# A change to a kernel

A Trainium2 kernel in raw Bass. Each change is traced through the code before it is run; then its result is given, and at the end why.

## The inputs

From the reference program:

~~~python
D_MODEL = 1024
BATCH = 1
SEQ = 256
DEPTH = 2
GRID_W = 64
CTX_LEN = 256
N_BRANCH = 3
BRANCH_W = 1024
Q_BLOCK = 128
EPS = 1e-6
ROPE_BASE = 10000.0
NEG_INF = -1e30
MLA_HEADS = 8
MLA_NOPE = 64
MLA_ROPE = 32
MLA_V = 128
MLA_Q_RANK = 384
MLA_KV_RANK = 256
DIFF_HEADS = 8
DIFF_HD = 64
DIFF_V = 2 * DIFF_HD
SWA_HEADS = 16
SWA_KV_HEADS = 4
SWA_GROUP = SWA_HEADS // SWA_KV_HEADS
SWA_HD = 64
WINDOW = 128
IN_SPLITS = (MLA_Q_RANK, MLA_KV_RANK, MLA_ROPE,
             DIFF_HEADS * 2 * DIFF_HD, DIFF_HEADS * 2 * DIFF_HD, DIFF_HEADS * DIFF_V,
             SWA_HEADS * SWA_HD, SWA_KV_HEADS * SWA_HD, SWA_KV_HEADS * SWA_HD,
             N_BRANCH * BRANCH_W, N_BRANCH * D_MODEL)
D_IN = sum(IN_SPLITS)
DEPTH_2 = 4
N_MIXERS = 3
CHUNK = 128
A_WIDTH = 2 * D_MODEL
A_GROUPS = 8
A_GROUP_DIM = A_WIDTH // A_GROUPS
HEAD_DIM = 128
B_HEADS = D_MODEL // HEAD_DIM
B_PATTERNS = ((128, 1), (512, 4), (2048, 16))
N_B_GROUPS = len(B_PATTERNS)
B_WIDTH = B_HEADS * HEAD_DIM
def setup_inputs(seed=0):
    out = dict(first_inputs(seed))
    for name, value in second_inputs(seed + 1).items():
        if name != "x":
            out[name + "_2"] = value
    return out
def setup_inputs(seed=0):
    import zlib
    import numpy as np
    out = dict(_drawn_inputs(seed))
    spreads = {}
    factors = {'b_mod': 3.304,
     'norm_g': 3.666,
     'mla_q_norm': 8.0,
     'mla_kv_norm': 8.0,
     'diff_subln': 6.383,
     'swa_sink': 8.0,
     'b_q_gain_2': 5.345,
     'b_k_gain_2': 6.35}
    for name, (base, spread) in spreads.items():
        noise = np.random.default_rng([zlib.crc32(name.encode()), seed]).standard_normal(out[name].shape)
        drawn = base * np.exp(spread * noise) if base else spread * noise
        out[name] = __import__('jax').numpy.asarray(drawn.astype(out[name].dtype))
    for name, factor in factors.items():
        out[name] = (out[name] * factor).astype(out[name].dtype)
    return out
~~~

## The kernel

This version passes the check below. Parts that the changes do not touch are left out, as marked.

~~~python
import math
from contextlib import ExitStack
import concourse.bass as bass
import numpy as np
from concourse import mybir
F32 = mybir.dt.float32
F32R = mybir.dt.float32r
ALU = mybir.AluOpType
ACT = mybir.ActivationFunctionType
AX_X = mybir.AxisListType.X
P = 128
D = 1024
KD = D // P
CTX_TILES = (0, 1)
LAT_TILES = (2, 3)
ALL_TILES = CTX_TILES + LAT_TILES
EPS = 1e-6
NEG = -1e30
QR, KVR, ROT, NOPE, MV, MH = 384, 256, 32, 64, 128, 8
# ... lines 20 to 22 left out
OFF_QC, OFF_KV, OFF_DQ, OFF_DK, OFF_DV = 0, 384, 672, 1696, 2720
# ... lines 24 to 29 left out
PART_SLOTS = 4
# ... lines 31 to 64 left out
    def up(self, name, key=None):
        self.count[name] = self.count.get(name, 0) + 1
        self.seen[name, key] = (name, self.count[name])
        return self.sem(name), 1
    def same(self, name, key, other):
        self.seen[name, key] = (other, self.count[other])
    def emptying(self, name, key, job):
        self.seen[name, key] = ("emptied", job)
    def at(self, name, key=None):
        if not self.known:
            return self.sem(name), 1
        other, value = self.known[name, key]
        if other == "emptied":
            return self.emptied(value)
        return self.sem(other), value
# ... lines 80 to 85 left out
    def filled(self, key):
        b, n = self.bank(key)
        return self.sem(f"bank{b}_filled"), n
    def emptied(self, key):
        b, n = self.bank(key)
        return self.sem(f"bank{b}_emptied"), n
    def empties(self, key):
        return self.sem(f"bank{self.bank(key)[0]}_emptied"), 1
class Unit:
    def __init__(self, kind, key, tiles, left, src, rows, col, width, **more):
        self.kind, self.key, self.tiles, self.left, self.width = kind, key, tiles, left, width
        kt = rows // P
        self.chunks = [(src, k, min(KT, kt - k), col, width) for k in range(0, kt, KT)]
        self.kt = kt
        self.more = more
        self.at = []
        self.riders = []
        self.pfirst = self.plast = None
def plan():
    steps, chunks, to_split = [], [], []
    def modulation_unit(l, j):
        return Unit("mod", ("mod", l, j), (0,), ("cond",), ("w_mod", l), D, 512 * j, 512)
    def gemm(*args, **more):
        return place(Unit(*args, **more))
    riding = [(sums, m) for sums in (modulation_unit(*lj) for lj in SUMMED) for m in range(D // (P * KT))]
    def place(u):
        u.pfirst = len(to_split)
        for n, chunk in enumerate(u.chunks):
            u.at.append(len(chunks))
            if u.kind != "mod":
                to_split.append(len(chunks))
            chunks.append(chunk)
            if u.key in CARRIERS and n % 2:
                sums, m = riding.pop(0)
                sums.at.append(len(chunks))
                u.riders.append((n, sums, m))
                chunks.append(sums.chunks[m])
        u.plast = len(to_split) - 1
        steps.append(("gemm", u, None))
        if u.riders and u.riders[-1][2] == len(u.riders[-1][1].chunks) - 1:
            steps.append(("modulation",) + u.riders[-1][1].key[1:])
        return u
    def with_turn(before):
        n = max(n for n, step in enumerate(steps) if step[0] == "gemm")
        steps[n] = ("gemm", steps[n][1], before)
    steps.append(("condition",))
    steps.append(("norm", 0, ALL_TILES))
    for l in (0, 1):
        qt = ALL_TILES if l == 0 else LAT_TILES
        w_in = ("w_in", l)
        if l == 0:
# ... lines 137 to 143 left out
            steps.append(("split_h", (2, 3)))
            place(modulation_unit(0, 3))
# ... lines 146 to 156 stand in the diff
        pend = []
        for j in range(4):
            gemm("mla_kv", ("ukv", l, j), ("keys", "ctx", "lat"), ("ckv", l), ("mla_w_ukv", l), KVR, 384 * j, 384,
# ... lines 160 to 197 left out
        for name, col, tiles in (("dq", OFF_DQ, qt), ("dk", OFF_DK, ALL_TILES)):
# ... lines 199 to 227 left out
        for j in range(2):
# ... lines 229 to 235 stand in the diff
        steps.append(("turn_h2", i, 1))
# ... lines 237 to 282 left out
                gemm("add", ("x2", i, q), LAT_TILES, ("by",), ("b_w_out_2", j), D, 512 * q, 512, j=q, by_tile=q == 0)
# ... lines 284 to 309 left out
    return CTX_TILES if t in CTX_TILES else ALL_TILES
# ... lines 311 to 314 left out
def program(nc, dram, out, known):
    ctx = ExitStack()
    with ctx:
        S = Signals(nc, ctx, known)
        steps, chunks, to_split = plan()
        units = [s[1] for s in steps if s[0] == "gemm"]
        top = [(nc.sbuf_base + 63) // 64 * 64]
        def place(name, shape, dt=F32, at=None):
            size = 4 * int(np.prod(shape[1:]))
            where = top[0] if at is None else at
            if at is None:
                top[0] += (size + 31) // 32 * 32
            return nc.alloc_sbuf_tensor_at(name, shape, dt, offset=where)
        X_AT = top[0]
        X = place("x", [P, 4, D])
        H_AT = top[0]
        HH = place("h_high", [P, KD, 512], F32R)
        HL = place("h_low", [P, KD, 512], F32R)
        RAW = place("w_raw", [P, RAW_SLOTS, KT, 512])
        WH_AT = top[0]
        WH = place("w_high_part", [P, PART_SLOTS, KT, 512], F32R)
        WL = place("w_low_part", [P, PART_SLOTS, KT, 512], F32R)
        MORE = place("w_raw_more", [P, 2 * PART_SLOTS, KT, 512], at=WH_AT)
        STG = place("stage", [P, 3072])
        PTS = place("probs_turned", [P, 1536])
        MODROW = PTS[:, 1024:1280]
        RT = place("rope_tmp", [P, 512])
        R = top[0]
        K16 = 16384
# ... lines 344 to 346 left out
        KH = place("k_high", [P, 8, 512], F32R, at=R + K16)
# ... lines 348 to 356 left out
        V = place("v", [P, 4, D], at=R + 2 * K16)
# ... lines 358 to 362 left out
        ACC_T = place("acc_turned", [P, KD, 512], at=R + 4 * K16)
        YH = place("y_high", [P, KD, 512], F32R, at=R)
        YL = place("y_low", [P, KD, 512], F32R, at=R + K16)
        MC = place("mla_c", [P, 4, QR + KVR + ROT], at=R + 3 * K16 + 20480)
        CH = place("c_high", [P, 5, 512], F32R, at=R + 3 * K16)
        CL = place("c_low", [P, 5, 512], F32R, at=R + 3 * K16 + 10240)
# ... lines 369 to 378 stand in the diff
        JUNK = place("squares_junk", [P, 2, D], at=R)
        U = place("a_u", [P, 2, 2048], at=R)
        VV = place("a_v", [P, 2, 2048], at=R + K16)
        WIDEH = place("wide_high", [P, 16, 256], F32R, at=R + 2 * K16)
# ... lines 383 to 385 left out
        WST = place("a_ws_turned", [P, 8, P], at=R + 4 * K16 + 12288)
        QTB = place("b_q_turned", [P, NBG, BH, 256], at=R)
        KTB = place("b_k_turned", [P, NBG, BH, 256], at=R + 24576)
# ... lines 389 to 393 left out
        XC = place("c_x", [P, 2, 2048], at=R)
        YC = place("c_y", [P, 2, 2048], at=R + K16)
        MT = place("c_pool_matrix", [P, 4, 384], at=R + 4 * K16)
        IDENT = place("ident", [P, P])
# ... lines 398 to 402 left out
        VCOL = place("vec_cols", [P, NVEC])
        VCOL2 = place("vec2_cols", [P, NVEC2])
        CCOL = place("cond_cols", [P, 2 * KD])
        COND = place("cond", [P, KD, 2])
        SIGC = place("cond_sigmoid", [P, KD, 2])
        UNUSED = place("table_results", [P, 32])
        MODV = place("mod_cols", [P, 2, 24, 2])
        HA = place("h_scale", [P, 2, KD, 2])
# ... lines 411 to 423 left out
        STAT = place("stats", [P, 3, 32])
# ... lines 425 to 428 left out
        banks = [ctx.enter_context(nc.psum_tensor(f"bank{b}", [P, 512], F32)) for b in range(8)]
# ... lines 430 to 434 left out
        def stage(n):
            return STG[:, 512 * (n % 4):512 * (n % 4) + 512]
# ... lines 437 to 441 left out
        def spare(n):
            return STG[:, 2048 + 512 * (n % 2):2560 + 512 * (n % 2)]
        def ps(key):
            return banks[S.bank(key)[0]]
# ... lines 446 to 470 left out
        part_of = {c: n for n, c in enumerate(to_split)}
# ... lines 472 to 493 left out
        def left_high_low(left, k, t):
            if left[0] == "h" and left[1] < 2:
                return HH[:, k, P * t:P * t + P], HL[:, k, P * t:P * t + P]
            c = P * (t - 2)
            if left[0] == "h":
                return HH[:, k, c:c + P], HL[:, k, c:c + P]
            if left[0] == "by":
                return HH[:, k, 256 + c:256 + c + P], HL[:, k, 256 + c:256 + c + P]
            if left[0] == "wide":
                return WIDEH[:, k, c:c + P], WIDEL[:, k, c:c + P]
            if left[0] == "pool":
                return WIDEH[:, 4 * left[1] + k, c:c + P], WIDEL[:, 4 * left[1] + k, c:c + P]
            s = slice(P * t, P * t + P)
            if left[0] == "c":
                return CH[:, k, s], CL[:, k, s]
# ... lines 509 to 515 stand in the diff
        def gated_sum(u, t):
            j = u.more["j"]
# ... lines 518 to 520 left out
        def by_part(part, t, half):
            return part[:, 4 * half:4 * half + 4, 256 + P * (t - 2):256 + P * (t - 2) + P]
# ... lines 523 to 530 stand in the diff
                return S.emptied(("turn", "c", left[1], k))
            if left[0] == "ckv":
                return S.emptied(("turn", "c", left[1], 3 + k))
            if left[0] == "y":
                return S.emptied(("turn", "y", left[1], left[2], k))
            if left[0] == "acc" and left[1] == 0:
                return S.at("acc_split", k)
            if left[0] == "acc":
                return S.emptied(("turn", "acc", left[1], k))
            if left[0] == "by":
                return S.emptied(("turn", "by", t, k // 4))
            if left[0] == "wide":
                return S.emptied(("turn", "wide", left[1], k // 2))
            return S.emptied(("turn", "pool", 2 * left[1] + k // 2))
# ... lines 545 to 553 stand in the diff
            return [(t, h) for t in qt for h in range(HEADS[r])]
        def by_vector(u, n):
            return u.kind == "b_qk" or (n % 2 == 1 and u.kind == "mla_q")
        def parted(u, t):
            l, cols = u.key[1], slice(P * t, P * t + P)
# ... lines 559 to 736 left out
        def _(pe):
# ... lines 738 to 743 left out
            def take(pool, key):
                b = POOL[pool][turns[pool] % len(POOL[pool])]
                turns[pool] += 1
                if uses[b]:
                    pe.wait_ge(*S.nth(f"bank{b}_emptied", uses[b]))
                uses[b] += 1
                S.use_bank(key, b, uses[b])
                return b
            def fills(b):
                return S.up(f"bank{b}_filled")
            def once(event):
                sem, value = event
                if (str(sem), value) not in waited:
                    waited.add((str(sem), value))
                    pe.wait_ge(sem, value)
            def turn_late(n, pieces):
                for piece in pieces:
                    late.append((n, piece))
            def gemm_by_tile(u):
                step = 0
                for t in u.tiles:
                    b = take("wide", (u.key, t))
                    for n, (src, k0, kt, col, width) in enumerate(u.chunks):
# ... lines 767 to 773 left out
                        for kk in range(kt):
                            k = k0 + kk
                            once(left_ready(u.left, k, t))
                            high, low = left_high_low(u.left, k, t)
                            o = banks[b][:, 0:width]
                            wh, wl = WH[:, slot, kk, 0:width], WL[:, slot, kk, 0:width]
                            pe.matmul(o, high, wh, start=(k == 0), stop=False)
                            pe.matmul(o, high, wl, start=False, stop=False)
                            mm = pe.matmul(o, low, wh, start=False, stop=(k == u.kt - 1))
                        if n == len(u.chunks) - 1:
                            mm.then_inc(*fills(b))
                            if t == u.tiles[-1]:
# ... lines 786 to 795 stand in the diff
                    for n in range(len(u.chunks)):
# ... lines 797 to 908 left out
            def turn(key, parts, pool="turn", after=()):
                for event in after:
                    once(S.at(*event))
                b = take(pool, key)
                for src, col in parts:
                    p, m = src.shape
                    mm = pe.transpose(banks[b][0:m, col:col + p], src, IDENT[0:p, 0:p])
                mm.then_inc(*fills(b))
# ... lines 917 to 938 left out
            def sum_up(l, j):
# ... lines 940 to 946 left out
                mm.then_inc(*fills(b))
            def select(l, j, pool):
# ... lines 949 to 951 left out
                for f in range(4):
                    mm = pe.matmul(banks[b][:, 2 * f:2 * f + 2], MODROW[0:98, P * (f % 2):P * (f % 2) + P],
                                   SEL[0:98, f // 2, :], start=True, stop=True)
                mm.then_inc(*fills(b))
            def norm(l, tiles):
                pass
# ... lines 958 to 965 stand in the diff
                turn_late(1 if half else 2, [(("turn", "h2", i, k // 2),
                               [(X[:, t, P * kk:P * kk + P], 256 * (kk - k) + P * (t - 2))
# ... lines 968 to 970 left out
            def mla_norm(l, part, tiles):
                pass
            def turn_c(l, part, tiles):
                turn_late(3 if part == "kv" else 0,
                          [(("turn", "c", l, k), [(MC[:, t, P * k:P * k + P], P * t) for t in tiles], "turn4",
                            [("c_normed", (l, part))]) for k in C_PIECES[part]])
                if part == "kv":
                    rot = slice(QR + KVR - NOPE, QR + KVR + ROT)
                    turn_late(3, [(("turn", "rot", l), [(MC[:, t, rot], P * t) for t in tiles], "turn4",
                                   [("k_rot", l)])])
# ... lines 981 to 1217 left out
            def c_pool(q):
# ... lines 1219 to 1221 left out
                for h in range(2):
                    b = take("turn4", ("turn", "pool", 2 * q + h))
                    for n in range(2):
# ... lines 1225 to 1228 left out
                        mm = pe.matmul(o[:, P:256], XC[:, 1, c:c + P], MT[:, q, 256:384], start=False, stop=True)
                    mm.then_inc(*fills(b))
            def store():
# ... lines 1232 to 1238 stand in the diff
                        turn_acc=turn_acc, b_first=b_first,
# ... lines 1240 to 1245 left out
        def _(act):
# ... lines 1247 to 1259 left out
            def prepare(upto):
                while prepared[0] < min(upto, len(to_split)):
                    n = prepared[0]
                    c = to_split[n]
                    _, _, kt, _, width = chunks[c]
                    raw, landed = landing(c)
                    act.wait_ge(*landed)
                    act.wait_ge(*S.at("w_used", to_split[n - PART_SLOTS] if n >= PART_SLOTS else last_in_part[n]))
                    nc.scalar.activation(WH[:, n % PART_SLOTS, 0:kt, 0:width], raw[:, 0:kt, 0:width],
                                         ACT.Copy).then_inc(*S.up("w_high", c))
                    prepared[0] += 1
            def take_spare():
                n = spares[0]
                spares[0] += 1
                if n >= 2:
                    act.wait_ge(*S.nth("spare_read", n - 1))
                return spare(n)
            def gemm(u, turned):
                if turned and turns_inside(u):
                    prepare(u.plast + PART_SLOTS - 1)
                    turn_qk(turned)
                    turned = None
                if u.kind == "mod":
                    if u.key[2] == 3:
                        prepare(1)
                    take_modulation(u.key)
# ... lines 1286 to 1291 stand in the diff
                    if turned:
                        turn_piece(turned, n)
                if turned:
                    for n in range(len(u.tiles), len(turned.tiles)):
                        turn_piece(turned, n)
                if u.key in before_norm:
                    prepare(u.plast + PART_SLOTS + 1)
                if u.key[0] == "z" and u.key[2:] == (0, 0):
                    load_table(ACT.Exp)
# ... lines 1301 to 1313 left out
            def take_out(u, t):
                w = u.width
                for key in ((u.key, t),):
                    src = ps(key)
                    if u.kind == "update":
                        l, j = u.more["l"], u.more["j"]
                        cols = slice(512 * j, 512 * j + 512)
                        if j == 1 and t == u.tiles[0]:
                            load_table(ACT.Sqrt)
# ... lines 1323 to 1331 stand in the diff
                    if u.kind in ("rope", "swa_k") and t in LAT_TILES:
# ... lines 1333 to 1338 left out
                    if u.kind == "mla_c":
                        off = u.more["off"]
                        nc.scalar.copy(MC[:, t, off:off + w], src[:, 0:w]).then_inc(*S.empties(key))
# ... lines 1342 to 1430 left out
            def norm(l, tiles):
                if l == 0:
# ... lines 1433 to 1436 left out
                    last.then_inc(*S.up("squares", 0))
                for t in tiles if l > 1 else ():
# ... lines 1439 to 1443 left out
                    last = nc.scalar.activation(JUNK[:, t - 2, :], X[:, t, :], ACT.Square, accum_out=STAT[:, 0, t:t + 1])
                if l > 1:
                    last.then_inc(*S.up("squares", l))
# ... lines 1447 to 1474 stand in the diff
                    if k % 4 == 0:
                        act.wait_ge(*S.at("h_affine", (0, k // 4)))
                    dst = take_spare()
                    if k % 4 != 2:
                        act.wait_ge(*S.filled(key))
                        for s in range(2):
                            cols = slice(256 * s, 256 * s + 256)
                            last = nc.scalar.activation(dst[:, cols] if k % 2 else HH[:, k, cols], ps(key)[:, cols],
                                                        ACT.Identity, scale=HA[:, 0, k, s:s + 1],
                                                        bias=MODV[:, 0, k, s:s + 1])
                        if k % 4 == 0:
                            last.then_inc(*S.up("turned_high", key))
# ... lines 1487 to 1532 left out
                    high(("turn", "rot", l), KH[NOPE:MQ, 0, :], ps(("turn", "rot", l))[NOPE:MQ, :])
# ... lines 1534 to 1621 left out
            def turn_y(l, r, qt):
                a = P * qt[0]
                for k in range(KD):
# ... lines 1625 to 1627 left out
                    col = VEC["subln"] + l
                    high(key, YH[:, k, a:512], ps(key)[:, a:512], scale=VCOL[:, col:col + 1] if r == 1 else None)
            def turn_acc(l, qt, half):
                if half == 0:
                    prepare(by_key[("t", l, 2, 1)].pfirst + 1 + PART_SLOTS)
                a = P * qt[0]
                for k in range(4 * half, 4 * half + 4):
# ... lines 1635 to 1641 stand in the diff
                load_table(ACT.Exp)
# ... lines 1643 to 1722 left out
            def store():
                pass
# ... lines 1725 to 1731 stand in the diff
                        turn_acc=turn_acc, b_first=b_first,
# ... lines 1733 to 1738 left out
        def _(dve):
# ... lines 1740 to 1748 left out
            def prepare(upto):
                while prepared[0] < min(upto, len(to_split)):
                    c = to_split[prepared[0]]
                    _, _, kt, _, width = chunks[c]
                    dve.wait_ge(*S.at("w_high", c))
                    s = prepared[0] % PART_SLOTS
                    raw, _ = landing(c)
                    if prepared[0] < PART_SLOTS:
                        dve.wait_ge(*S.at("w_used", last_in_part[PART_SLOTS + prepared[0]]))
                    v.tensor_tensor(WL[:, s, 0:kt, 0:width], raw[:, 0:kt, 0:width],
                                    WH[:, s, 0:kt, 0:width].bitcast(F32), ALU.subtract).then_inc(*S.up("w_low", c))
                    prepared[0] += 1
                    if c in carried:
                        add_modulation(*carried[c])
# ... lines 1763 to 1811 left out
            def gemm(u, turned):
                if turned and turns_inside(u):
                    prepare(u.plast + PART_SLOTS - 1)
# ... lines 1815 to 1820 stand in the diff
                    take_out(u, t)
                    if turned:
                        turn_piece(turned, n)
                if turned:
                    for n in range(len(u.tiles), len(turned.tiles)):
                        turn_piece(turned, n)
                if u.key in before_norm:
                    prepare(u.plast + PART_SLOTS + 1)
            def take_out(u, t):
                for key in ((u.key, t),):
# ... lines 1831 to 1917 left out
                    elif kind == "update":
# ... lines 1919 to 1921 left out
                        dve.wait_ge(*S.emptied(("gate", l, s, j)))
                        if l == 0:
                            dve.wait_ge(S.sem(f"x{t}_back"), 16)
                        v.tensor_tensor(halves(RT[:, :]), halves(src[:, :]), gate(l, s, j),
                                        ALU.mult).then_inc(*S.empties(key))
# ... lines 1927 to 1933 stand in the diff
                        v.tensor_tensor(X[:, t, cols], X[:, t, cols], src[:, :], ALU.add).then_inc(*S.empties(key))
                        S.emptying("x_updated", (2 + u.key[1], t, j), key)
                    elif kind == "a_v":
                        spares[0] += 1
                        dve.wait_ge(*S.emptied(key))
                        v.memset(CC[:, 0, 0:1], 0.0).then_inc(*S.up("spare_read", key))
                        dve.wait_ge(*S.at("spare_read", key))
# ... lines 1941 to 2017 left out
            def modulation(l, j):
# ... lines 2019 to 2030 left out
                for half in range(2) if l == 0 else ():
                    if j == half + 2:
                        a = VEC["norm_g"] + 4 * half
                        g = VCOL[:, a:a + 4].unsqueeze(2).to_broadcast([P, 4, 2])
                        v.scalar_tensor_tensor(out=HA[:, 0, 4 * half:4 * half + 4, :],
                                               in0=MODV[:, 0, KD + 4 * half:KD + 4 * half + 4, :], scalar=1.0, in1=g,
                                               op0=ALU.add, op1=ALU.mult).then_inc(*S.up("h_affine", (0, half)))
                if l and all((l, q) in modulated for q in range(4)) and ("h", l) not in modulated:
                    modulated.add(("h", l))
                    g = VCOL[:, VEC["norm_g"] + KD * l:VEC["norm_g"] + KD * l + KD].unsqueeze(2).to_broadcast([P, KD, 2])
                    v.scalar_tensor_tensor(out=HA[:, l, :, :], in0=MODV[:, l, KD:2 * KD, :], scalar=1.0, in1=g,
                                           op0=ALU.add, op1=ALU.mult).then_inc(*S.up("h_affine", l))
# ... lines 2043 to 2049 stand in the diff
                dve.wait_ge(*S.at("deviation", l))
                link(v.reciprocal(STAT[:, 2, a:b], STAT[:, 1, a:b]))
# ... lines 2052 to 2058 stand in the diff
                            v.tensor_scalar(XN[:, t, cols], X[:, t, cols], STAT[:, 2, t:t + 1], None,
                                            ALU.mult).then_inc(*S.up("normed", (l, t, half)))
                else:
                    if l == 2:
                        ins = v.tensor_tensor(RSTD[:, :], RSTD[:, :], STAT[:, 2, 2:4], ALU.mult)
                    else:
# ... lines 2065 to 2093 stand in the diff
                    dst = spare(spares[0] + k - which[0])
                    if k >= 2:
                        dve.wait_ge(*S.at("spare_read", ("turn", "h", 0, k - 2)))
                    dve.wait_ge(*S.filled(key))
                    if k % 4 == 0:
                        dve.wait_ge(*S.at("turned_high", key))
                    for s in range(2):
                        ins = v.tensor_scalar(dst[:, 256 * s:256 * s + 256], ps(key)[:, 256 * s:256 * s + 256],
                                              HA[:, 0, k, s:s + 1], MODV[:, 0, k, s:s + 1], ALU.mult, ALU.add)
                    ins.then_inc(*S.empties(key))
                if which[0] % 4 == 0:
                    dve.wait_ge(*S.at("h_affine", (0, which[0] // 4)))
# ... lines 2106 to 2284 left out
            def turn_y(l, r, qt):
                a = P * qt[0]
                for k in range(KD):
# ... lines 2288 to 2290 left out
                    col = VEC["subln"] + l
                    low(key, YL[:, k, a:512], ps(key)[:, a:512], YH[:, k, a:512],
                        scale=VCOL[:, col:col + 1] if r == 1 else None)
            def turn_acc(l, qt, half):
# ... lines 2295 to 2297 left out
                for k in range(4 * half, 4 * half + 4):
# ... lines 2299 to 2305 stand in the diff
            def gates(l, kinds):
                pass
# ... lines 2308 to 2433 left out
            def store():
# ... lines 2435 to 2441 stand in the diff
                        turn_acc=turn_acc, b_first=b_first,
# ... lines 2443 to 2495 left out
    _, known = built(None)
    nc, _ = built(known)
    r = _run(nc, [arrays], core_ids=[0])
    return r.results[0]["out_0_dram"]
~~~

## The check

Each version is built for the chip and then run in the instruction-level simulator with its race detector on. The run must end, and the outputs must be finite and agree with the reference within bounds. A version can fail by a data race, a semaphore race, a deadlock, NaN or inf, wrong values, a read of memory that it has not written, or a refusal by the build. The simulator fills memory that was never written with NaN and refuses most reads of bytes that still belong to an earlier tile. The race detector takes semaphore waits and drains, with what follows from them, as order. Queue order serves between TensorE's matmuls and transposes, except in the row-tile case below; on another engine it does not order a compute instruction's write after an earlier compute instruction's read, whatever the distance. It also counts as data races, when nothing orders them, two engines on one PSUM bank and 32-partition quadrant, reads included; two matmuls from different row tiles of one tiling mode into one bank and quadrant; and two Pool instructions in which different Q7 cores both read or both write the same 16 partitions, the cores being counted from each operand's start partition. A wait on an engine's compute instruction covers its earlier compute instructions. Most reads of SBUF or PSUM bytes last written under another tensor's name are refused, padding included.

## Change 1, to the kernel above

~~~diff
--- before.py
+++ after.py
@@ -146,11 +146,7 @@
             steps.append(("modulation", 0, 1))
             steps.append(("modulation", 0, 3))
             steps.append(("split_h", (4, 5, 6, 7)))
-        else:
-            steps.append(("norm", l, ALL_TILES))
-            steps.append(("turn_h", l, 0))
-            steps.append(("turn_h", l, 1))
-        gemm("mla_c", ("kvc", l), ALL_TILES, ("h", l), w_in, D, OFF_KV, KVR + ROT, off=QR)
+        gemm("mla_c", ("kvc", l), ALL_TILES, ("h", l), w_in, D, OFF_KV, KVR + ROT, off=QR, by_side=l == 1)
         steps.append(("mla_norm", l, "kv", ALL_TILES))
         steps.append(("turn_c", l, "kv", ALL_TILES))
         gemm("mla_c", ("qc", l), qt, ("h", l), w_in, D, OFF_QC, QR, off=0)
@@ -229,7 +225,12 @@
             if j and l:
                 steps.append(("mask_spatial", 0))
                 steps.append(("turn_h2", 0, 0))
-            gemm("update", ("o", l, j), qt, ("acc", l), ("w_out", l), D, 512 * j, 512, j=j, l=l)
+            renewing = j == 1 and l == 0
+            if renewing:
+                steps.append(("renew_ctx",))
+            gemm("update", ("o", l, j), qt, ("acc", l), ("w_out", l), D, 512 * j, 512, j=j, l=l, by_tile=renewing)
+            if renewing:
+                steps.append(("renew_lat",))
     for i in range(4):
         kind, j = i % 3, i // 3
         lay = ("h", 2 + i)
@@ -369,10 +370,11 @@
         XN = place("x_normed", [P, 4, D], at=R + 3 * K16)
         G = place("g", [P, 4, D], at=R + 2 * K16)
         G_T = place("g_turned", [P, KD, 512], at=R + 2 * K16)
-        GATE = place("gate", [P, 2, D], at=H_AT)
+        XN1 = place("x_normed_1", [P, 4, D], at=R + K16)
         GATE_LAT = place("gate_lat", [P, KD, 512], at=H_AT)
         SUMS_X = place("mod_sums_by_x", [P, 2, 512], at=X_AT)
         SUMS_V = place("mod_sums_by_v", [P, 2, 512], at=R + 2 * K16 + 3 * K16 // 4)
+        AH_G = place("acc_high_by_g", [P, KD, 512], F32R, at=R + 2 * K16)
         AH = place("acc_high", [P, KD, 512], F32R, at=H_AT + K16)
         AL = place("acc_low", [P, KD, 512], F32R, at=R + 3 * K16)
         JUNK4 = place("update_junk", [P, 4, D], at=R)
@@ -509,7 +511,7 @@
             if left[0] == "ckv":
                 return CH[:, 3 + k, s], CL[:, 3 + k, s]
             if left[0] == "acc":
-                return AH[:, k, s], AL[:, k, s]
+                return (AH if left[1] else AH_G)[:, k, s], AL[:, k, s]
             return YH[:, k, s], YL[:, k, s]
         def left_all(left, k):
             return (HH[:, k, :], HL[:, k, :]) if left[0] == "h" else (YH[:, k, :], YL[:, k, :])
@@ -523,8 +525,10 @@
         def left_ready(left, k, t=None):
             if left[0] == "cond":
                 return S.at("cond")
-            if left[0] == "h" and left[1] < 2:
-                return S.at("spare_read", ("turn", "h", left[1], k))
+            if left[0] == "h" and left[1] == 0:
+                return S.at("spare_read", ("turn", "h", 0, k))
+            if left[0] == "h" and left[1] == 1:
+                return S.at("spare_read", ("turn", "hs", (0 if t in CTX_TILES else 4) + k // 2))
             if left[0] == "h":
                 return S.emptied(("turn", "h2", left[1] - 2, k // 2))
             if left[0] == "c":
@@ -545,9 +549,12 @@
         def gate(l, s, j):
             if l:
                 return GATE_LAT[:, 2 * j:2 * j + 2, 256:512]
-            return GATE[:, s, 512 * j:512 * j + 512].rearrange("p (a c) -> p a c", a=2)
+            return halves(stage(0) if (s, j) == (1, 1) else PTS[:, 1024 * s + 512 * j:1024 * s + 512 * j + 512])
         def halves(a):
             return a.rearrange("p (a c) -> p a c", a=2)
+        def side_piece(p):
+            s, k = p // 4, 2 * (p % 4)
+            return s, k, HH[:, k:k + 2, 256 * s:256 * s + 256], HL[:, k:k + 2, 256 * s:256 * s + 256]
         def squares(t):
             return QT[:, :, P * t:P * t + P]
         def items(l, r, qt):
@@ -786,10 +793,44 @@
                                 S.same("w_used", c, f"bank{b}_filled")
                         elif t == u.tiles[-1]:
                             mm.then_inc(*S.up("w_used", c))
+            def gemm_by_side(u):
+                open_banks = {}
+                step = 0
+                for side in (CTX_TILES, LAT_TILES):
+                    for n, (src, k0, kt, col, width) in enumerate(u.chunks):
+                        while late and late[0][0] <= step:
+                            turn(*late.pop(0)[1])
+                        step += 1
+                        c = u.at[n]
+                        if side == CTX_TILES:
+                            pe.wait_ge(*S.at("w_low", c))
+                        slot = part_of[c] % PART_SLOTS
+                        for t in side:
+                            if n == 0:
+                                open_banks[t] = take("wide", (u.key, t))
+                            b = open_banks[t]
+                            for kk in range(kt):
+                                k = k0 + kk
+                                once(left_ready(u.left, k, t))
+                                high, low = left_high_low(u.left, k, t)
+                                o = banks[b][:, 0:width]
+                                wh, wl = WH[:, slot, kk, 0:width], WL[:, slot, kk, 0:width]
+                                pe.matmul(o, high, wh, start=(k == 0), stop=False)
+                                pe.matmul(o, high, wl, start=False, stop=False)
+                                mm = pe.matmul(o, low, wh, start=False, stop=(k == u.kt - 1))
+                            if n == len(u.chunks) - 1:
+                                mm.then_inc(*fills(b))
+                                if t == u.tiles[-1]:
+                                    S.same("w_used", c, f"bank{b}_filled")
+                            elif t == u.tiles[-1]:
+                                mm.then_inc(*S.up("w_used", c))
             def gemm(u, turned):
                 open_banks = {}
                 if u.more.get("by_tile"):
                     gemm_by_tile(u)
+                    return
+                if u.more.get("by_side"):
+                    gemm_by_side(u)
                     return
                 if u.kind == "mod":
                     j = u.key[2]
@@ -958,8 +999,18 @@
             def h_piece(l, k, pool="turn4"):
                 return (("turn", "h", l, k), [(XN[:, t, P * k:P * k + P], P * t) for t in ALL_TILES], pool,
                         [("normed_ctx" if t in CTX_TILES else "normed", (l, t, k // 4)) for t in ALL_TILES])
-            def turn_h(l, half):
-                turn_late(half, [h_piece(l, k) for k in range(4 * half, 4 * half + 4)])
+            def renewed(p):
+                s, k, _, _ = side_piece(p)
+                tiles = LAT_TILES if s else CTX_TILES
+                return (("turn", "hs", p), [(XN1[:, t, P * (k + q):P * (k + q) + P], 256 * q + P * (t % 2))
+                                            for q in range(2) for t in tiles], "turn4",
+                        [("renewed_odd" if t % 2 else "renewed_even", (t, k // 4)) for t in tiles])
+            def renew_ctx():
+                for n, p in ((12, 0), (12, 1), (13, 2), (13, 3)):
+                    turn_late(n, [renewed(p)])
+            def renew_lat():
+                for n, p in ((3, 4), (3, 5), (4, 6), (4, 7)):
+                    turn_late(n, [renewed(p)])
             def split_h(which):
                 pass
             def turn_h2(i, half):
@@ -1232,7 +1283,7 @@
                 pass
             todo = dict(gemm=gemm, vectors=vectors, condition=condition, modulation=modulation, norm=norm, small=small,
                         lambda_sums=lambda_sums,
-                        turn_h=turn_h, split_h=split_h, turn_h2=turn_h2, mla_norm=mla_norm, turn_c=turn_c,
+                        renew_ctx=renew_ctx, renew_lat=renew_lat, split_h=split_h, turn_h2=turn_h2, mla_norm=mla_norm, turn_c=turn_c,
                         turn_qk=turn_qk,
                         attend_first=attend_first, attend=attend, head_norm=head_norm, turn_y=turn_y,
                         head_squares=head_squares,
@@ -1286,6 +1337,9 @@
                     if u.key[2] == 3:
                         prepare(2)
                     return
+                if u.key == ("o", 0, 1):
+                    renew(u)
+                    return
                 prepare(u.plast + PART_SLOTS)
                 for n, t in enumerate(u.tiles):
                     take_out(u, t)
@@ -1323,9 +1377,11 @@
                         act.wait_ge(*S.at("x_updated", (l, t, j)))
                         last = nc.scalar.activation(JUNK4[:, t, cols], X[:, t, cols], ACT.Square,
                                                     accum_out=STAT[:, 0, 4 * j + t:4 * j + t + 1])
-                        if j == 1 and t == u.tiles[-1]:
-                            last.then_inc(*S.up("squares", 1 if l == 0 else "final"))
+                        if l and j == 1 and t == u.tiles[-1]:
+                            last.then_inc(*S.up("squares", "final"))
                             prepare(u.plast + PART_SLOTS + 1)
+                        if l == 0 and j == 1 and t % 2:
+                            last.then_inc(*S.up("squares", (1, t // 2)))
                         continue
                     if u.kind in ("add", "branch", "c_g"):
                         continue
@@ -1447,28 +1503,59 @@
                 act.wait_ge(*S.at("variance", l))
                 a, b = tiles[0], tiles[-1] + 1
                 nc.scalar.activation(STAT[:, 1, a:b], STAT[:, 1, a:b], ACT.Sqrt).then_inc(*S.up("deviation", l))
-                if l < 2:
+                if l == 0:
                     act.wait_ge(*S.at("x_inverse", l))
                     for half in range(2):
                         cols = slice(512 * half, 512 * half + 512)
                         for t in CTX_TILES:
                             nc.scalar.activation(XN[:, t, cols], X[:, t, cols], ACT.Copy,
                                                  scale=STAT[:, 2, t:t + 1]).then_inc(*S.up("normed_ctx", (l, t, half)))
-            def turn_h(l, half):
-                for k in range(KD) if half else ():
-                    key = ("turn", "h", l, k)
-                    if k == 0:
-                        act.wait_ge(*S.at("h_affine", l))
-                    dst = take_spare()
-                    if k % 2 == 0:
-                        act.wait_ge(*S.filled(key))
-                        for s in range(2):
-                            last = nc.scalar.activation(dst[:, 256 * s:256 * s + 256],
-                                                        ps(key)[:, 256 * s:256 * s + 256], ACT.Identity,
-                                                        scale=HA[:, l, k, s:s + 1], bias=MODV[:, l, k, s:s + 1])
-                        last.then_inc(*S.empties(key))
-                    act.wait_ge(*S.emptied(key))
-                    nc.scalar.activation(HH[:, k, :], dst, ACT.Copy).then_inc(*S.up("turned_high", key))
+            def renew_ctx():
+                pass
+            def renew_lat():
+                pass
+            def renew(u):
+                kvc = by_key["kvc", 1].pfirst
+                prepare(u.plast + 1)
+                for t in CTX_TILES:
+                    take_out(u, t)
+                normalise(0)
+                act.wait_ge(*S.at("h_affine", 1))
+                renew_piece(0)
+                renew_piece(1)
+                take_out(u, 2)
+                prepare(kvc + 1)
+                renew_piece(2)
+                prepare(kvc + 2)
+                renew_piece(3)
+                prepare(kvc + 4)
+                take_out(u, 3)
+                normalise(1)
+                for p in range(4, 8):
+                    renew_piece(p)
+            def normalise(s):
+                t = 2 * s
+                act.wait_ge(*S.at("variance", (1, s)))
+                nc.scalar.activation(STAT[:, 1, t:t + 2], STAT[:, 1, t:t + 2],
+                                     ACT.Sqrt).then_inc(*S.up("deviation", (1, s)))
+                act.wait_ge(*S.at("x_inverse", (1, s)))
+                for half in range(2):
+                    cols = slice(512 * half, 512 * half + 512)
+                    nc.scalar.activation(XN1[:, t, cols], X[:, t, cols], ACT.Copy,
+                                         scale=STAT[:, 2, t:t + 1]).then_inc(*S.up("renewed_even", (t, half)))
+            def renew_piece(p):
+                key = ("turn", "hs", p)
+                s, k, hi, _ = side_piece(p)
+                dst = take_spare()
+                if p % 2 == 0:
+                    act.wait_ge(*S.filled(key))
+                    for q in range(2):
+                        last = nc.scalar.activation(dst[:, 256 * q:256 * q + 256],
+                                                    ps(key)[:, 256 * q:256 * q + 256], ACT.Identity,
+                                                    scale=HA[:, 1, k + q, s:s + 1], bias=MODV[:, 1, k + q, s:s + 1])
+                    last.then_inc(*S.empties(key))
+                act.wait_ge(*S.emptied(key))
+                nc.scalar.activation(hi, halves(dst), ACT.Copy).then_inc(*S.up("turned_high", key))
             def split_h(which):
                 for k in which:
                     key = ("turn", "h", 0, k)
@@ -1635,7 +1722,8 @@
                     key = ("turn", "acc", l, k)
                     if l == 0:
                         act.wait_ge(*S.at("acc_summed", (0, 2, k % 4, half)))
-                        nc.scalar.activation(AH[:, k, :], ACC_T[:, k, :], ACT.Copy).then_inc(*S.up("turned_high", key))
+                        nc.scalar.activation(AH_G[:, k, :], ACC_T[:, k, :],
+                                             ACT.Copy).then_inc(*S.up("turned_high", key))
                         continue
                     high(key, AH[:, k, a:512], ps(key)[:, a:512])
             def b_first():
@@ -1725,7 +1813,7 @@
             by_key = {u.key: u for u in units}
             todo = dict(gemm=gemm, vectors=vectors, condition=condition, modulation=modulation, norm=norm, small=small,
                         lambda_sums=lambda_sums,
-                        turn_h=turn_h, split_h=split_h, turn_h2=turn_h2, mla_norm=mla_norm, turn_c=turn_c,
+                        renew_ctx=renew_ctx, renew_lat=renew_lat, split_h=split_h, turn_h2=turn_h2, mla_norm=mla_norm, turn_c=turn_c,
                         turn_qk=turn_qk,
                         attend_first=attend_first, attend=attend, head_norm=head_norm, turn_y=turn_y,
                         head_squares=head_squares,
@@ -1815,6 +1903,9 @@
                     turn_qk(turned)
                     turned = None
                 if u.kind == "mod":
+                    return
+                if u.key == ("o", 0, 1):
+                    renew(u)
                     return
                 prepare(u.plast + PART_SLOTS)
                 for n, t in enumerate(u.tiles):
@@ -1927,7 +2018,7 @@
                         dve.wait_ge(*S.emptied(key))
                         link(v.tensor_tensor(X[:, t, cols], X[:, t, cols], RT[:, :], ALU.add))
                         S.same("x_updated", (l, t, j), "vector_step")
-                        if j == 1 and t == u.tiles[-1]:
+                        if l and j == 1 and t == u.tiles[-1]:
                             prepare(u.plast + PART_SLOTS + 1)
                     elif kind == "add":
                         dve.wait_ge(*S.filled(key))
@@ -2043,7 +2134,7 @@
             def deviation(l, tiles):
                 a, b = tiles[0], tiles[-1] + 1
                 dve.wait_ge(*S.at("squares", l))
-                if l in (1, "final"):
+                if l not in range(6):
                     link(v.tensor_tensor(STAT[:, 0, a:b], STAT[:, 0, a:b], STAT[:, 0, 4 + a:4 + b], ALU.add))
                 v.tensor_scalar(STAT[:, 1, a:b], STAT[:, 0, a:b], 1.0 / D, EPS, ALU.mult,
                                 ALU.add).then_inc(*S.up("variance", l))
@@ -2052,7 +2143,7 @@
                 S.same("x_inverse", l, "vector_step")
             def norm(l, tiles):
                 deviation(l, tiles)
-                if l < 2:
+                if l == 0:
                     for half in range(2):
                         cols = slice(512 * half, 512 * half + 512)
                         for t in LAT_TILES:
@@ -2065,29 +2156,62 @@
                         ins = v.tensor_copy(RSTD[:, :], STAT[:, 2, 2:4])
                     ins.then_inc(*S.up("rstd", l))
                     dve.wait_ge(*S.at("rstd", l))
-            def turn_h(l, half):
-                if half == 0:
-                    return
-                def affine(k):
-                    key = ("turn", "h", l, k)
-                    n = spares[0] + k
-                    if n >= 2 and k >= 2:
-                        dve.wait_ge(*S.at("spare_read", ("turn", "h", l, k - 2)))
+            def renew_ctx():
+                pass
+            def renew_lat():
+                pass
+            def renew(u):
+                kvc = by_key["kvc", 1].pfirst
+                first_spare = spares[0]
+                spares[0] += 8
+                def normalise(s):
+                    t = 2 * s + 1
+                    deviation((1, s), (2 * s, 2 * s + 1))
+                    for half in range(2):
+                        cols = slice(512 * half, 512 * half + 512)
+                        v.tensor_scalar(XN1[:, t, cols], X[:, t, cols], STAT[:, 2, t:t + 1], None,
+                                        ALU.mult).then_inc(*S.up("renewed_odd", (t, half)))
+                def affine(p):
+                    key = ("turn", "hs", p)
+                    s, k, _, _ = side_piece(p)
+                    dst = spare(first_spare + p)
+                    if p >= 2:
+                        dve.wait_ge(*S.at("spare_read", ("turn", "hs", p - 2)))
                     dve.wait_ge(*S.filled(key))
-                    for s in range(2):
-                        ins = v.tensor_scalar(spare(n)[:, 256 * s:256 * s + 256], ps(key)[:, 256 * s:256 * s + 256],
-                                              HA[:, l, k, s:s + 1], MODV[:, l, k, s:s + 1], ALU.mult, ALU.add)
+                    for q in range(2):
+                        ins = v.tensor_scalar(dst[:, 256 * q:256 * q + 256], ps(key)[:, 256 * q:256 * q + 256],
+                                              HA[:, 1, k + q, s:s + 1], MODV[:, 1, k + q, s:s + 1], ALU.mult, ALU.add)
                     ins.then_inc(*S.empties(key))
-                dve.wait_ge(*S.at("h_affine", l))
+                def piece_low(p):
+                    key = ("turn", "hs", p)
+                    _, _, hi, lo = side_piece(p)
+                    dve.wait_ge(*S.at("turned_high", key))
+                    v.tensor_tensor(lo, halves(spare(first_spare + p)), hi.bitcast(F32),
+                                    ALU.subtract).then_inc(*S.up("spare_read", key))
+                prepare(u.plast + 1)
+                for t in CTX_TILES:
+                    take_out(u, t)
+                normalise(0)
+                take_out(u, 2)
+                dve.wait_ge(*S.at("h_affine", 1))
                 affine(1)
-                for k in range(KD):
-                    key = ("turn", "h", l, k)
-                    dve.wait_ge(*S.at("turned_high", key))
-                    v.tensor_tensor(HL[:, k, :], spare(spares[0] + k), HH[:, k, :].bitcast(F32),
-                                    ALU.subtract).then_inc(*S.up("spare_read", key))
-                    if k % 2 and k + 2 < KD:
-                        affine(k + 2)
-                spares[0] += KD
+                piece_low(0)
+                piece_low(1)
+                prepare(kvc + 1)
+                affine(3)
+                piece_low(2)
+                prepare(kvc + 2)
+                piece_low(3)
+                prepare(kvc + 3)
+                take_out(u, 3)
+                prepare(kvc + 4)
+                normalise(1)
+                affine(5)
+                piece_low(4)
+                piece_low(5)
+                affine(7)
+                piece_low(6)
+                piece_low(7)
             def split_h(which):
                 def affine(k):
                     key = ("turn", "h", 0, k)
@@ -2299,7 +2423,7 @@
                     key = ("turn", "acc", l, k)
                     if l == 0:
                         dve.wait_ge(*S.at("turned_high", key))
-                        v.tensor_tensor(AL[:, k, :], ACC_T[:, k, :], AH[:, k, :].bitcast(F32),
+                        v.tensor_tensor(AL[:, k, :], ACC_T[:, k, :], AH_G[:, k, :].bitcast(F32),
                                         ALU.subtract).then_inc(*S.up("acc_split", k))
                         continue
                     low(key, AL[:, k, a:512], ps(key)[:, a:512], AH[:, k, a:512])
@@ -2435,7 +2559,7 @@
                 pass
             todo = dict(gemm=gemm, vectors=vectors, condition=condition, modulation=modulation, norm=norm, small=small,
                         lambda_sums=lambda_sums,
-                        turn_h=turn_h, split_h=split_h, turn_h2=turn_h2, mla_norm=mla_norm, turn_c=turn_c,
+                        renew_ctx=renew_ctx, renew_lat=renew_lat, split_h=split_h, turn_h2=turn_h2, mla_norm=mla_norm, turn_c=turn_c,
                         turn_qk=turn_qk,
                         attend_first=attend_first, attend=attend, head_norm=head_norm, turn_y=turn_y,
                         head_squares=head_squares,
~~~

### Trace

1. Inventory, in diff order.
- Plan: the layer-1 `norm` and `turn_h` steps go; `kvc,1` becomes `by_side`; `o,0,1` becomes `by_tile`, with `renew_ctx` before it and `renew_lat` after.
- Buffers: `GATE` goes; `XN1` appears at R+K16, 16384 bytes; `AH_G` at R+2*K16, 16384 bytes.
- `left_high_low` and `left_ready` take new sources; `gate` for l=0 moves to `PTS` and `stage(0)`; `side_piece` is added.
- PE: `gemm_by_side`, `renewed`, late turns at steps 12, 12, 13, 13 and 3, 3, 4, 4.
- ACT: `renew`, `normalise`, `renew_piece`; squares signalled per pair of tiles; the split writes `AH_G`.
- DVE: a matching `renew`; `deviation` takes tuple keys; the low part reads `AH_G`.

2. Are weights resident for both new loop orders? The existing by-tile path serves `("x2", i, 0)` with D rows, so four parts hold one D-row unit if KT is 2, as the step numbers 12 and 13 imply. Four tiles of `o,0,1` take steps 0-15, and tile 3 starts at step 12. In `gemm_by_side`, the context side has steps 0-3 and the latent side 4-7. `w_used` comes only at `t == u.tiles[-1]`, so a slot is kept through both sides. Both orders keep their weights.

3. Does `o,0,1` deadlock? PE takes tile 3's bank, then turns hs 0 and 1. These need `renewed_even` for tile 0 and `renewed_odd` for tile 1. ACT does `prepare(u.plast + 1)`, takes out tiles 0 and 1, signals squares (1,0), and normalises after DVE's variance and inverse. For the variance DVE needs only those squares, and for the inverse also ACT's square root. Both normalisations are free of tile 3. ACT then reads hs0 and waits for hs1 to be emptied. DVE reaches `affine(1)` after tile 2, whose bank filled by step 11. No cycle.

4. Middle trip. ACT's `prepare(kvc + 1)` needs `w_used` of `o,0,1` chunk 0, raised by PE at step 12 after turns 0 and 1. DVE's `piece_low(0)` needs ACT's high copy, made earlier. DVE's `prepare(kvc + 1)` then needs ACT's high part, which follows ACT's `take_out(u, 2)`; DVE updated X for tile 2 before. At step 13 PE turns hs 2 and 3 together before its matmuls. ACT piece 2 waits for `spare_read` of hs0, already issued by DVE. DVE's `affine(3)` uses hs1's spare and waits for that read. ACT's `prepare(kvc + 2)` needs step 13's matmul, which waits for neither pieces 2 nor 3. It proceeds.

5. Last trip. DVE waits for `turned_high` of hs3. ACT piece 3 comes after `prepare(kvc + 2)`, and DVE has emptied hs3. ACT's `prepare(kvc + 4)` needs tile 3's last matmul, on which PE waits for nothing more. Both engines take out tile 3. DVE's `prepare(kvc + 4)` precedes its `normalise(1)`, and ACT has already prepared those parts. PE's `kvc` context trips use hs0-3; at step 3 it turns hs4 and hs5, at step 4 hs6 and hs7. Step 4's chunk uses k=0,1 from hs4. The pieces need no `kvc` bank to empty, so no cycle forms here either.

6. After renewal both engines run `prepare(u.plast + PART_SLOTS)` for `kvc`, reaching three later parts. These need `kvc` chunks 0-2 released at steps 4-6. PE can reach those steps: the latent pieces were finished before this prepare, and the four wide banks' previous `o,0,1` contents were emptied by DVE. The reordered waits close.

7. Are columns and scales right? For p=3, `side_piece` gives s=0, k=6. PE places k=6 in bank columns 0-255 and k=7 in 256-511. The affine uses `HA[:, 1, k + q, s:s + 1]`, and the output is two k rows, each 256 wide. For p=7, s=1 and tiles 2 and 3 land at 256-511 of each row, matching `P * t`. `k // 4` gives normalised half 1 for k=4 and 6. Correct values.

8. Could a layer-1 reader without t start early? `None in CTX_TILES` is false, so it waits for hs 4+k//2. DVE raises `spare_read` in p order; waiting for hs4 covers hs0-3. At k=7 it covers hs7. This cannot expose an unfinished context side.

9. Spare reuse: ACT's `take_spare` for n waits for increment n-1, the read of spare n-2. DVE reserves eight with `spares[0] += 8`, and ACT calls eight times, so parity stays equal. DVE's write for p=1 follows older reads by DVE; the linked X additions in `take_out` supply completion waits between, so queue order is not being relied on. p=3, 5, 7 wait for hs1, hs3, hs5.

10. Could `XN1` overwrite live bytes? It covers `YL` and the key storage. Its writers have waited for `o,0,1` fills, and PE matmuls complete in order, so the older Y reads have ended. JUNK4 covers R to R+K16, disjoint. `AH_G` shares index and size with `G_T`; each `AH_G[:, k]` waits for the corresponding `acc_summed`. PE reads `AH_G`, written under that name by ACT; its wait for DVE's `acc_split` covers both halves. The printed lines do not show the sum's exact operands. AL stays until `o,0,1` fills, and CH replaces it only after later transposes.

11. With `GATE` and layer-0 AH out of the H range, early HH/HL writes meet only old GEMM reads, ahead on PE. The gates need four 512-wide slices: PTS 0:512, 512:1024, 1024:1536, and stage 0:512. Spare starts at stage 2048, disjoint. MODROW overlaps PTS 1024:1280; SUMS_X lies over X, which indicates the carried sums kept there end before X returns. The exact gate and modulation placement is left out. Later wide banks wait for tile emptying, which orders a layer-1 stage overwrite after the gate read.

12. Statistics: squares (1,0) come after tiles 0 and 1, (1,1) after 2 and 3. `l not in range(6)` is true for both tuples and for "final". DVE adds columns 4+a to a, over 0:2 then 2:4; the first add is disjoint from ACT's writes to column 6, and the second waits for squares (1,1). Square root and inverse touch the same separate pairs. HA is awaited by both engines. Each HS bank is read by one engine only: ACT for even, DVE for odd.

13. Operands: fp32 transposes go to fp32 banks; high and low outputs keep F32R with shape [P,2,256] on both sides; no Pool instruction touches PSUM. DVE uses `by_key`, whose definition there is left out; no printed line contradicts it.

14. No fault follows from the printed lines. The riskiest new access is the ACT write of HH during `o,0,1`; moving the gates to PTS and stage, with PE order behind the filled bank, closes it. Residual risk lies in unseen gate placement and R+2*K16 users. Forecast: pass.

Verdict before the run: it passes the check (chance of passing: 75 in 100).

### Result

The version passed the check. It also gave the right result on a Trainium2 chip.

## Why change 1 passed

A near version read memory that it had not written, or went out of bounds:

~~~text
RuntimeError: Attempt to read data for sbuf tensor acc_high_88 (id: 45) accessed memory that's potentially conflicting with
  - h_low_51 (line 328, 
~~~

From that version to this one:

~~~diff
--- before.py
+++ after.py
@@ -2424,5 +2424,5 @@
                     if l == 0:
                         dve.wait_ge(*S.at("turned_high", key))
-                        v.tensor_tensor(AL[:, k, :], ACC_T[:, k, :], AH[:, k, :].bitcast(F32),
+                        v.tensor_tensor(AL[:, k, :], ACC_T[:, k, :], AH_G[:, k, :].bitcast(F32),
                                         ALU.subtract).then_inc(*S.up("acc_split", k))
                         continue
~~~

The easiest place to break is the layer-0 high accumulator, because three parties must agree on its new place. `HH` takes 8 × 512 × 4 = 16384 bytes, so `h_low` starts at `H_AT + K16`, exactly where `AH` lies. The change needs those bytes free: `piece_low` writes `HL` through `side_piece` while PE still multiplies tile 3 of `("o", 0, 1)`. So layer 0 gets `AH_G` at `R + 2 * K16`. ACT writes `AH_G[:, k, :]`, PE reads `(AH if left[1] else AH_G)`, and DVE subtracts `AH_G[:, k, :].bitcast(F32)` after waiting for `turned_high`. PE waits for `acc_split`.

The near version differs only in the DVE operand, which is still `AH[:, k, :]`. Nothing writes `acc_high` in layer 0 any more, and its bytes belong to `h_low`. That is the pair in the message, `acc_high_88` against `h_low_51`. The deciding rule is the check's: most reads of bytes last written under another tensor's name are refused, and this subtraction's read is one of them. In the old kernel ACT's write to `AH[:, k, :]` just before the subtraction protected that read. On a chip the near version would likely subtract stale data, giving wrong low parts (not run). This version gave the right result on the chip.

The trace in hindsight. Step 10 came nearest to the deciding risk: it follows ACT's write of `AH_G` to PE's read under the same name. The DVE operand, the only line that differs in the near version, is merely listed in step 1 as "the low part reads `AH_G`"; no later step tests it, and step 14 names the ACT write of HH as the riskiest access. Steps 9, 10, 11 and 13 rested in part on left-out lines: `link`, the operands of the sum, the gate and modulation placement, and DVE's `by_key`. The pass shows that no fault arose from these in the checked build and run. The slot, step and column counts in steps 2 to 8 recount correctly if KT is 2, which step 2 infers and no printed line states.

To carry over. When one phase of a shared buffer moves to a new name and place, check the writer and every reader of that phase, the subtraction that forms the low part as well as the matmul operand, for the new name.
